# A change to a kernel

A Trainium2 kernel in raw Bass. Each change is traced through the code before it is run; then its result is given, and at the end why.

## The inputs

From the reference program:

~~~python
D_MODEL = 1024
BATCH = 1
SEQ = 256
DEPTH = 1
GRID_W = 64
CTX_LEN = 256
EPS = 1e-6
RET_HEADS = 4
RET_QK_DIM = 128
RET_V_DIM = 256
RET_QK_WIDTH = RET_HEADS * RET_QK_DIM
RET_V_WIDTH = RET_HEADS * RET_V_DIM
RET_CHUNK = 128
ROPE_BASE = 10000.0
HY_WIDTH = 512
HY_SHORT = 3
HY_POS_DIM = 33
HY_BANDS = (HY_POS_DIM - 1) // 2
HY_FFN = 64
HY_DECAY_TARGET = 1e-2
HY_FAST_PCT = 0.3
HY_SLOW_PCT = 1.5
N_GROUPS = 4
EXPERTS_PER_GROUP = 8
N_EXPERTS = N_GROUPS * EXPERTS_PER_GROUP
TOP_K = 2
EXPERT_HIDDEN = 512
MOE_BLOCK = 128
IN_WIDTH = 2 * RET_QK_WIDTH + 2 * RET_V_WIDTH + 3 * HY_WIDTH + 2 * D_MODEL
IN_SPLITS = (RET_QK_WIDTH, 2 * RET_QK_WIDTH, 2 * RET_QK_WIDTH + RET_V_WIDTH, 2 * RET_QK_WIDTH + 2 * RET_V_WIDTH, 2 * RET_QK_WIDTH + 2 * RET_V_WIDTH + 3 * HY_WIDTH, 2 * RET_QK_WIDTH + 2 * RET_V_WIDTH + 3 * HY_WIDTH + D_MODEL)
DEPTH_2 = 2
GROUP_W = D_MODEL // N_GROUPS
HEAD_DIM = 64
N_HEADS = GROUP_W // HEAD_DIM
NA_WIN_ROWS = 8
NA_WIN_COLS = 16
def setup_inputs(seed=0):
    out = dict(first_inputs(seed))
    for name, value in second_inputs(seed + 1).items():
        if name != "x":
            out[name + "_2"] = value
    return out
def setup_inputs(seed=0):
    import zlib
    import numpy as np
    out = dict(_drawn_inputs(seed))
    spreads = {}
    factors = {'norm1_g': 3.118,
     'norm2_g': 2.702,
     'b_in': 4.908,
     'hy_conv_b': 6.227,
     'hy_ffn_b1': 8.0,
     'hy_ffn_freq': 7.681,
     'hy_ffn_b2': 8.0,
     'router_group_b': 8.0,
     'router_expert_b': 7.102,
     'norm1_g_2': 8.0,
     'norm2_g_2': 4.669,
     'na_rpb_2': 59.807,
     'sgu_ln_g_2': 8.0,
     'sgu_ln_b_2': 8.0,
     'sgu_b_2': 8.0,
     'diff_lq1_2': 8.0,
     'diff_lk1_2': 8.0,
     'diff_lq2_2': 8.0,
     'diff_lk2_2': 8.0,
     'diff_subln_g_2': 64.0,
     'final_g_2': 9.064}
    for name, (base, spread) in spreads.items():
        noise = np.random.default_rng([zlib.crc32(name.encode()), seed]).standard_normal(out[name].shape)
        drawn = base * np.exp(spread * noise) if base else spread * noise
        out[name] = jnp.asarray(drawn.astype(out[name].dtype))
    for name, factor in factors.items():
        out[name] = (out[name] * factor).astype(out[name].dtype)
    return out
~~~

## The kernel

This version passes the check below. Parts that the changes do not touch are left out, as marked.

~~~python
from contextlib import ExitStack, contextmanager
import math
import numpy as np
import concourse.bass as bass
from concourse import mybir
F32 = mybir.dt.float32
ALU = mybir.AluOpType
ACT = mybir.ActivationFunctionType
AX_X = mybir.AxisListType.X
P = 128
D = 1024
DT = D // P
T = 256
TT = T // P
# ... lines 15 to 25 left out
GROUPS = 4
PER_GROUP = 8
EXPERTS = GROUPS * PER_GROUP
HIDDEN = 512
HT = HIDDEN // P
CAP = 32
QUAD = 4
QUADS = EXPERTS // QUAD
IN_W = 2 * QK_W + 2 * V_W + 3 * HY + 2 * D
LAYERS = 2
GW = 256
HD = 64
# ... lines 38 to 56 left out
    out, at = {}, 0
# ... lines 58 to 61 left out
def build(nc, a, out):
    ctx = ExitStack()
    with ctx:
        def sem(name):
            return ctx.enter_context(nc.semaphore(name))
        def sb(name, shape, scope=ctx):
            return scope.enter_context(nc.sbuf_tensor(name, shape, F32))
        bank = [ctx.enter_context(nc.psum_tensor(f"bank{i}", [P, 512], F32)) for i in range(8)]
# ... lines 70 to 79 left out
        at = {}
# ... lines 81 to 171 left out
        def load_ahead(sp, last, upto=None):
# ... lines 173 to 182 left out
        sems = {"act_order": sem("act_order"), "dve_order": sem("dve_order")}
# ... lines 184 to 186 left out
        def S(name):
            if name not in sems:
                if spare:
                    sems[name] = spare.pop()
                else:
                    sems[name] = sem(f"signal{made[0]}")
                    made[0] += 1
                counts[name] = 0
            return sems[name]
        @contextmanager
        def stage():
            with nc.Block() as block:
                if retired:
                    @block.gpsimd
                    def _(pool):
                        for s in retired:
                            pool.sem_clear(s)
                yield block
            settled.update(freed)
            spare.extend(retired)
            retired.clear()
            for name in [n for n in sems if not n.endswith("_order")]:
                retired.append(sems.pop(name))
        def in_turn(eng, order):
            def step(ins, name=order):
                s = S(name)
                ins.then_inc(s, 1)
                counts[name] += 1
                eng.wait_ge(s, counts[name])
            return step
        def all_of(eng, *instructions, order="dve_order"):
            for ins in instructions:
                ins.then_inc(sems[order], 1)
                counts[order] += 1
            eng.wait_ge(sems[order], counts[order])
        col_at, n_cols = offsets(COLS)
        row_at, n_rows = offsets(ROWS)
        row2_at, n_rows2 = offsets(ROWS2)
# ... lines 225 to 229 left out
        xT = sb("xT", [P, DT, T])
        cT = sb("cT", [P, DT, T])
        hT = sb("hT", [P, DT, 2 * T])
        tmp = sb("tmp", [P, DT, 2 * T])
        conds = sb("conds", [P, DT, 4])
        cond_pair = sb("cond_pair", [P, 2, DT, 32])
        ones = sb("ones", [P, P])
        eps = sb("eps", [P, 1])
        rstd = sb("rstd", [P, 2 * T])
        mods = [sb(f"mod{i}", [P, 48, 2]) for i in range(1 + LAYERS)]
        mod = mods[0]
        gain = sb("gain", [P, DT, 2])
        base = sb("base", [P, n_base])
        router_b = sb("router_b", [P, GROUPS + EXPERTS])
        ident = base[:, 0:P]
        def C0(name, n=None):
            o, w = base_at[name]
            return base[:, o:o + (w if n is None else n)]
        def col(name, i=0, n=1):
            return cols[:, col_at[name][0] + i:col_at[name][0] + i + n]
# ... lines 250 to 278 left out
            def act(self, act, c):
                act.wait_ge(S(self.chunk), c + 1)
                if c >= self.depth:
                    act.wait_ge(S(self.turns), c - self.depth + 1)
                nc.scalar.copy(self.part[c % self.depth], self.sums[c % self.depth][:, :]).then_inc(S(self.parted), 1)
            def dve(self, dve, c):
                for n in ([c - 1] if c >= 1 else []) + ([c] if c == len(self.jobs) - 1 else []):
                    dve.wait_ge(S(self.turns), n + 1)
                    sums = self.turned[n % self.depth][:, :].rearrange("p (j g c) -> p j c g", j=4, g=4)[:, :, 0:2, :]
                    nc.vector.tensor_reduce(self.jobs[n][1], sums, AX_X, ALU.add).then_inc(S(self.added), 1)
            def load(self, sp):
                load_ahead(sp, self.jobs[-1][0])
        def four_of(name, mod, first, pair):
            first_chunk = at[name][0]
            where = at[name] if isinstance(at[name], list) else [first_chunk + n for n in range(4)]
            return [(where[n], mod[:, 4 * (first + n):4 * (first + n) + 4, :], pair) for n in range(4)]
        def add_ada_bias(mod, lo, hi, bias):
            return nc.vector.tensor_tensor(mod[:, lo:hi, :], mod[:, lo:hi, :],
                                           bias.rearrange("p (i a) -> p i a", a=1).to_broadcast([P, hi - lo, 2]), ALU.add)
# ... lines 298 to 305 left out
        def biased(dst, b, func=ACT.Identity):
            return ("s", lambda e, p: e.activation(dst, p, func, bias=b))
        x_tokens = lambda k: hT[:, k, 0:T]
        xs, cs = slice(0, T), slice(T, 2 * T)
        with ExitStack() as b1:
# ... lines 311 to 333 left out
            with ExitStack() as br:
# ... lines 335 to 338 left out
                with ExitStack() as qkv:
# ... lines 340 to 497 left out
                        def _(sp):
                            sp.dma_start(hy_w1, a["hy_w1"]).then_inc(S("mlp_loaded"), 16)
                            sp.dma_start(feats, a["feats"]).then_inc(S("mlp_loaded"), 16)
                            sp.dma_start(hy_w2, a["hy_w2"]).then_inc(S("mlp_loaded"), 16)
                            sp.dma_start(hy_vec, a["hy_vec"]).then_inc(S("mlp_loaded"), 16)
                            load_ahead(sp, -1, 1)
                            sp.dma_start(xT[:, :, :], a["xT"]).then_inc(S("x_loaded"), 16)
                            load_ahead(sp, -1, ADA0)
                            load_ahead(sp, at["ada"][0], in0[0] + 1)
                            sp.dma_start(cT[:, :, :], a["ctxT"]).then_inc(S("ctx_loaded"), 16)
                            sp.dma_start(c1[:, :], a["const1"]).then_inc(S("const_loaded"), 16)
                            sp.dma_start(rows[:, 0:QK_W + V_W], a["rows"][:, 0:QK_W + V_W].to_broadcast([P, QK_W + V_W]))\
                                .then_inc(S("rows_loaded"), 16)
                            sp.dma_start(early[:, 0:2 * 512], a["early"][:, 0:2 * 512]).then_inc(S("early_loaded"), 16)
                            load_ahead(sp, max(t[0] for t in tiles))
# ... lines 513 to 555 left out
                                all_of(dve, *[nc.vector.tensor_scalar(D_of(h), two_tiles(E1("after")), log_g[:, h:h + 1], None,
                                                                      ALU.mult) for h in range(HEADS)])
# ... lines 558 to 711 left out
                    with stage() as block:
# ... lines 713 to 839 left out
                        def _(sp):
                            load_ahead(sp, at["ret_o"][0] + 1)
                            sp.wait_ge(S("mix_tile"), MIX)
                            sp.dma_start(cT[:, :, :], a["ctx2T"]).then_inc(S("ctx_loaded"), 16)
                            load_ahead(sp, at["out"][0] + 1)
                        @block.vector
                        def _(dve):
# ... lines 847 to 950 left out
                        def _(act):
# ... lines 952 to 956 left out
                            for t in range(TT):
                                act.wait_ge(S("z_turned"), t + 1)
                                nc.scalar.copy(zt[:, t, :], bank[4 + t][:, :]).then_inc(S("zt_ready"), 1)
                            ada.act(act, 0)
                            for n in range(2 * HEADS):
# ... lines 962 to 964 left out
                                nc.scalar.copy(ST[:, n, :], bank[4 + n % 2][:, 0:VD]).then_inc(S("state_out"), 1)
                            ada.act(act, 1)
                            for n in range(4):
                                act.wait_ge(S("z_spec"), n + 1)
                                nc.scalar.copy((ZR, ZR, ZS, ZS)[n][:, n % 2, :], bank[n][:, :]).then_inc(S("z_spec_out"), 1)
# ... lines 970 to 977 left out
                            for h in range(HEADS):
# ... lines 979 to 982 left out
                                nc.scalar.copy(src, bank[h][:, :].rearrange("p (a t) -> p a t", a=2)).then_inc(S("ret_out"), 1)
# ... lines 984 to 996 left out
                            for i in range(4):
                                act.wait_ge(S("out_added"), i + 1)
                                nc.scalar.activation(tmp[:, i, cs], xT[:, i, :], ACT.Square).then_inc(S("x_sq"), 1)
# ... lines 1000 to 1002 left out
                            for k in range(DT):
                                act.wait_ge(S("ctx_unit"), k + 1)
                                nc.scalar.activation(hT[:, k, cs], hT[:, k, cs], ACT.Identity, bias=mods[1][:, k, 1:2])
                                if k % 2 == 1:
                                    i = 4 + k // 2
                                    act.wait_ge(S("out_added"), i + 1)
                                    nc.scalar.activation(tmp[:, i, cs], xT[:, i, :], ACT.Square).then_inc(S("x_sq"), 1)
# ... lines 1010 to 1012 left out
        with ExitStack() as b2:
            c2 = sb("c2", [P, n_c2], b2)
            sgu_b = sb("sgu_b", [P, LAYERS, 2, P], b2)
            sgu_w = sb("sgu_w", [P, LAYERS, 4, P], b2)
# ... lines 1017 to 1019 left out
            rows2 = sb("rows2", [P, n_rows2], b2)
            weight = sb("weight", [P, TT, EXPERTS], b2)
            chosen = sb("chosen", [P, TT, EXPERTS], b2)
            over = sb("over", [P, TT, EXPERTS], b2)
            flag = sb("flag", [P, 1], b2)
            flag_i = b2.enter_context(nc.sbuf_tensor("flag_i", [P, 1], mybir.dt.int32))
# ... lines 1026 to 1029 left out
            def row2(name, i=0, n=None):
                o, w = row2_at[name]
                return rows2[:, o + i:o + i + (w if n is None else n)]
            def C2(name, i=0, n=None):
                o, w = c2_at[name]
                return c2[:, o + i:o + i + (w if n is None else n)]
            lam_init = [0.8 - 0.6 * math.exp(-0.3 * l) for l in range(LAYERS)]
            beside_experts = b2.enter_context(ExitStack())
            work = sb("ctx_work", [P, 16, T], beside_experts)
# ... lines 1039 to 1073 stand in the diff
            prob = [work[:, 10:12, :], work[:, 0:2, :]]
            probT = work[:, 12:16, :].rearrange("p (m j) t -> p m j t", m=2)
            sq_c = work[:, 0:8, :]
            yT_c = tmp[:, 0:4, :].rearrange("p a (b t) -> p (a b) t", t=T)
            spec_c = tmp[:, 4:6, :]
            lnsq_c = tmp[:, 6, :].rearrange("p (n c) -> p n c", n=TT)
# ... lines 1080 to 1109 left out
            def ctx_pe(pe, g, i):
# ... lines 1111 to 1182 left out
            def ctx_act(act, g, i):
# ... lines 1184 to 1227 left out
            def ctx_dve(dve, g, i):
                tt, ts = nc.vector.tensor_tensor, nc.vector.tensor_scalar
# ... lines 1230 to 1326 left out
            def attend_dve(dve, s):
                if s < UNITS:
                    for m in range(2):
                        dve.wait_ge(K("score"), 2 * s + m + 1)
                        nc.vector.tensor_reduce(stat[:, s % 2, 0, m:m + 1], score_bank(s, m),
                                                AX_X, ALU.min).then_inc(K("max"), 1)
# ... lines 1333 to 1381 left out
            def ctx_act_beside(act, g, n):
# ... lines 1383 to 1389 left out
                if g == 5 and n == 3:
                    act.wait_ge(K("dsum"), 1)
                    nc.scalar.activation(dsq_c, bank[4][:, :], ACT.Sqrt, bias=eps[:, 0:1]).then_inc(K("droot"), 1)
# ... lines 1393 to 1396 left out
                if g == CTX_FF1 - 1 and n == 2:
                    for k in range(DT):
                        act.wait_ge(K("n2_unit"), k + 1)
                        nc.scalar.activation(hT[:, k, cs], hT[:, k, cs], ACT.Identity, bias=mods[1][:, 24 + k, 1:2])\
                            .then_inc(K("h2"), 1)
            def ctx_dve_beside(dve, g, n):
# ... lines 1403 to 1413 left out
                if g == CTX_FF1 - 1 and n == 1:
                    all_of(dve, nc.vector.scalar_tensor_tensor(
                        out=gain[:, :, 1:2], in0=mods[1][:, 32:40, 1:2], scalar=1.0,
                        in1=col("norm2_g_2", 0, 8).rearrange("p (k a) -> p k a", a=1), op0=ALU.add, op1=ALU.mult))
                    dve.wait_ge(K("n2_root"), 1)
                    all_of(dve, nc.vector.reciprocal(rstd[:, cs], rstd[:, cs]))
                    for k in range(DT):
# ... lines 1421 to 1584 stand in the diff
                    return {1: (0, 1), 3: (2, 3)}.get(i, ())
                with stage() as block:
                    @block.tensor
                    def _(pe):
# ... lines 1589 to 1626 left out
                        def scatter(q, half_d):
                            if half_d == 0:
                                pe.wait_ge(S("moe_y"), 2 * q + 2)
                                pe.wait_ge(S("moe_rows"), 2 * min(q + 1, QUADS - 1) + 2)
                            for k in range(4 * half_d, 4 * half_d + 4):
                                if k >= 4 and k % 2 == 0:
                                    pe.wait_ge(S("moe_added"), DT * q + k - 2)
                                mm = pe.matmul(side[(k // 2) % 2][:, (k % 2) * T:(k % 2 + 1) * T], yb[:, k * P:(k + 1) * P],
# ... lines 1635 to 1640 stand in the diff
                                ctx_pe(pe, 3 * q, i)
                                if q >= 1 and i < 2:
                                    scatter(q - 1, i)
                                if q < QUADS:
# ... lines 1645 to 1658 left out
                            for i in range(4):
# ... lines 1660 to 1662 left out
                                if i == 1 and q + 1 < QUADS:
# ... lines 1664 to 1666 left out
                                for n in pieces_after(i):
                                    down_piece(q, n)
# ... lines 1669 to 1680 stand in the diff
                                ctx_act(act, 3 * q, i)
                                if q < QUADS:
                                    for n in pieces_after(i):
                                        ctx_act_beside(act, 3 * q, n)
                            if q == QUADS:
# ... lines 1686 to 1692 left out
                            for i in range(4):
                                ctx_act(act, 3 * q + 2, i)
                                if i == 0:
                                    act.wait_ge(S("moe_turn"), q + 1)
                                    nc.scalar.copy(hidT, four(up[0])).then_inc(S("moe_hidT"), 1)
# ... lines 1698 to 1702 left out
                            nc.scalar.copy(yb[:, 0:512], up[1][:, :]).then_inc(S("moe_y"), 1)
                    @block.vector
                    def _(dve):
                        def rows(q):
                            dve.wait_ge(S("moe_gather"), 2 * q + 2)
                            nc.vector.tensor_copy(rowsT[:, 4:8, :], four(side[1])).then_inc(S("moe_rows"), 1)
                        def add(q, half_d):
                            for k in range(4 * half_d, 4 * half_d + 4):
                                dve.wait_ge(S("moe_scatter"), DT // 2 * q + k // 2 + 1)
                                nc.vector.scalar_tensor_tensor(out=xT[:, k, :],
# ... lines 1713 to 1718 stand in the diff
                                ctx_dve(dve, 3 * q, i)
                                if q >= 1 and i < 2:
                                    add(q - 1, i)
                                if q < QUADS:
# ... lines 1723 to 1740 left out
                            nc.vector.tensor_copy(yb[:, 512:1024], up[0][:, :]).then_inc(S("moe_y"), 1)
            beside_experts.close()
            with ExitStack() as s:
# ... lines 1744 to 1753 left out
                with stage() as block:
                    ov_pe, ov_load = S("over_pe"), S("over_loaded")
                    @block.sync
                    def _(sp):
                        with if_over(sp):
                            with sp.Fori(0, QUADS) as q:
                                for x in range(QUAD):
                                    sp.wait_ge(ov_pe, (q * QUAD + x) * STEPS + 1)
                                    for m in range(3):
                                        dst = w2_all if m == 2 else w13[:, m, :]
                                        v = a[EXPERT_W[m]][bass.ds(q, 1), :, :, x * HIDDEN:(x + 1) * HIDDEN]
                                        sp.dma_start(dst.rearrange("p (n c) -> p n c", n=8),
                                                     v.rearrange("a n p c -> p (a n) c")).then_inc(ov_load, 16)
                    @block.tensor
                    def _(pe):
# ... lines 1769 to 1800 left out
                    def _(act):
                        with if_over(act):
                            with act.Fori(0, QUADS) as q:
                                for x in range(QUAD):
                                    e = q * QUAD + x
                                    act.wait_ge(ov_pe, e * STEPS + 2)
                                    nc.scalar.copy(wrow[:, :], bank[4][:, 0:T]).then_inc(S("over_row"), 1)
                                    for h in range(HT):
                                        act.wait_ge(ov_pe, e * STEPS + (3 + h))
                                        act.wait_ge(S("over_hid"), e * HT + (h + 1))
                                        nc.scalar.activation(silu[:, h % 2, :], bank[6 + h % 2][:, 0:T], ACT.Silu)\
                                            .then_inc(S("over_act"), 1)
                    @block.vector
                    def _(dve):
# ... lines 1815 to 1837 left out
            W = sb("second_work", [P, FT, T], second)
# ... lines 1839 to 1849 left out
            ada_part = [W[:, i:i + 2, :].rearrange("p a t -> p (a t)") for i in (28, 30)]
# ... lines 1851 to 1882 left out
            with stage() as block:
                @block.tensor
                def _(pe):
                    def in_tile(l, n):
# ... lines 1887 to 1900 left out
                        dst = in_bank(l, n)[:, 0:T]
# ... lines 1902 to 2100 left out
                def _(sp):
                    def load_biases(l):
                        for h in range(HEADS):
                            for r in range(4):
                                sp.dma_start(biases[(r % 2) * GRID_W:(r % 2 + 1) * GRID_W, 2 * h + r // 2, :],
                                             a["rpb"][l, h, :, 7 - r:11 - r, :].rearrange("q i c -> q (i c)"))\
                                    .then_inc(S("biases_loaded"), 16)
                    load_biases(0)
                    load_ahead(sp, at["ff1_0"][0] - 1)
                    sp.wait_ge(S("exp"), 2 * UNITS)
                    load_biases(1)
                    load_ahead(sp, at["ff2_1"][0] + 15)
                    store(sp)
# ... lines 2114 to 2415 left out
    ident = np.eye(P, dtype=f32)
# ... lines 2417 to 2420 left out
        part = u // (2 * n_freq)
        v = u % (2 * n_freq)
        first = v < n_freq
# ... lines 2424 to 2461 left out
    c2 = {
        "swap": swap2, "cos": cos2, "sin": sin2,
        "token_dft": tile(np.concatenate([np.cos(a1), np.sin(a1)], 1)),
        "channel_dft": np.concatenate([blk(np.cos(a2)), -blk(np.sin(a2))], 1),
        "window": np.where(inside, 0.0, -1e30), "head_mean": np.kron(np.eye(2), np.ones((HD, HD))) / HD,
    }
# ... lines 2468 to 2483 left out
    base, const1, early, const2, feats = constants()
# ... lines 2485 to 2500 left out
    sgu_b = x["sgu_b_2"].reshape(LAYERS, 2, 2, P).transpose(2, 0, 1, 3)
# ... lines 2502 to 2529 left out
~~~

## The check

Each version is built for the chip and then run in the instruction-level simulator with its race detector on. The run must end, and the outputs must be finite and agree with the reference within bounds. A version can fail by a data race, a semaphore race, a deadlock, NaN or inf, wrong values, a read of memory that it has not written, or a refusal by the build. The simulator fills memory that was never written with NaN and refuses most reads of bytes that still belong to an earlier tile. The race detector takes semaphore waits and drains, with what follows from them, as order. Queue order serves between TensorE's matmuls and transposes, except in the row-tile case below; on another engine it does not order a compute instruction's write after an earlier compute instruction's read, whatever the distance. It also counts as data races, when nothing orders them, two engines on one PSUM bank and 32-partition quadrant, reads included; two matmuls from different row tiles of one tiling mode into one bank and quadrant; and two Pool instructions in which different Q7 cores both read or both write the same 16 partitions, the cores being counted from each operand's start partition. A wait on an engine's compute instruction covers its earlier compute instructions. Most reads of SBUF or PSUM bytes last written under another tensor's name are refused, padding included.

## Change 1, to the kernel above

~~~diff
--- before.py
+++ after.py
@@ -1039,35 +1039,11 @@
             stat = sb("ctx_stat", [P, 2, 3, 2], beside_experts)
             lnst_c = sb("ctx_lnst", [P, TT, 2], beside_experts)
             gl_c = sb("ctx_gl", [P, 1], beside_experts)
-            routing = beside_experts.enter_context(ExitStack())
-            router = sb("router", [P, DT, GROUPS + EXPERTS], routing)
             kept = {}
             def K(name):
                 if name not in kept:
                     kept[name] = sem("ctx_" + name)
                 return kept[name]
-            with stage() as block:
-                @block.vector
-                def _(dve):
-                    all_of(dve, nc.vector.reciprocal(rstd[:, xs], rstd[:, xs]))
-                    for k in range(DT):
-                        nc.vector.scalar_tensor_tensor(out=hT[:, k, xs], in0=xT[:, k, :], scalar=gain[:, k, 0:1],
-                                                       in1=rstd[:, xs], op0=ALU.mult, op1=ALU.mult)\
-                            .then_inc(S("n2_unit"), 1)
-                @block.scalar
-                def _(act):
-                    for k in range(DT):
-                        act.wait_ge(S("n2_unit"), k + 1)
-                        nc.scalar.activation(hT[:, k, xs], hT[:, k, xs], ACT.Identity, bias=mods[0][:, 24 + k, 0:1])
-                @block.sync
-                def _(sp):
-                    sp.dma_start(router[:, :, :], a["router_w"]).then_inc(K("router"), 16)
-                    sp.dma_start(rows2[:, :], a["rows2"].to_broadcast([P, n_rows2])).then_inc(K("tables"), 16)
-                    sp.dma_start(c2[:, :], a["const2"]).then_inc(K("tables"), 16)
-                    for h in range(2):
-                        sp.dma_start(sgu_b[h * HD:(h + 1) * HD, :, :, :], a["sgu_b"][h:h + 1].to_broadcast([HD, LAYERS, 2, P]))\
-                            .then_inc(K("tables"), 16)
-                    sp.dma_start(sgu_w[:, :, :, :], a["sgu_wT"]).then_inc(K("tables"), 16)
             IN_TILE, OUT_TILE, FF1_TILE, FF2_TILE = 0, 18, 26, 58
             aT_c, naq_c, dfq_c = work[:, 0:2, :], work[:, 2:4, :], work[:, 4:6, :]
             su_c, sv_c = work[:, 6:8, :], work[:, 8:10, :]
@@ -1421,164 +1397,31 @@
                         nc.vector.scalar_tensor_tensor(out=hT[:, k, cs], in0=cT[:, k, :], scalar=gain[:, k, 1:2],
                                                        in1=rstd[:, cs], op0=ALU.mult, op1=ALU.mult)\
                             .then_inc(K("n2_unit"), 1)
-            with ExitStack() as s:
-                L = sb("L", [P, TT, GROUPS + EXPERTS], s)
-                small = sb("small", [P, TT, 16], s)
-                wide4 = [sb(f"wide4_{i}", [P, TT, GROUPS], s) for i in range(3)]
-                wide32 = [sb(f"wide32_{i}", [P, TT, EXPERTS], s) for i in range(4)]
-                ada = Modulations(four_of("ada2_router", mods[1], 8, 1), bank[2:4], bank[4:6], [tmp[:, 0, :], tmp[:, 1, :]],
-                                  ident)
-                with stage() as block:
-                    @block.tensor
-                    def _(pe):
-                        pe.wait_ge(K("router"), 16)
-                        for t in range(TT):
-                            for k in range(DT):
-                                mm = pe.matmul(bank[t][:, 0:36], hT[:, k, t * P:(t + 1) * P], router[:, k, :],
-                                               start=k == 0, stop=k == DT - 1)
-                            mm.then_inc(S("logits"), 1)
-                        for n in range(4):
-                            ada.pe(pe, n)
-                        for n in range(4):
-                            ctx_pe(pe, -1, n)
-                    @block.sync
-                    def _(sp):
-                        ada.load(sp)
-                        sp.wait_ge(K("tables"), 80)
-                    @block.scalar
-                    def _(act):
-                        do = in_turn(act, "act_order")
-                        act.wait_ge(S("group_shifted"), 1)
-                        do(nc.scalar.activation(wide4[2][:, :, :], wide4[0][:, :, :], ACT.Exp), "group_exp")
-                        for n in range(4):
-                            ada.act(act, n)
-                        act.wait_ge(S("top_gap"), 1)
-                        do(nc.scalar.activation(small[:, :, 6:7], small[:, :, 5:6], ACT.Exp), "gap_exp")
-                        for n in range(4):
-                            ctx_act(act, -1, n)
-                    @block.vector
-                    def _(dve):
-                        do = in_turn(dve, "dve_order")
-                        tt, ts = nc.vector.tensor_tensor, nc.vector.tensor_scalar
-                        sc = lambda i: small[:, :, i:i + 1]
-                        w4 = lambda x: x.to_broadcast([P, TT, GROUPS])
-                        w32 = lambda x: x.to_broadcast([P, TT, EXPERTS])
-                        iota = lambda n: C0("iota", n).rearrange("p (a e) -> p a e", a=1).to_broadcast([P, TT, n])
-                        reduce = nc.vector.tensor_reduce
-                        def first_where_max(x, best, first, hot, hot2, n, wn):
-                            do(reduce(best, x, AX_X, ALU.max))
-                            do(tt(hot, x, wn(best), ALU.is_equal))
-                            do(ts(hot, hot, -100.0, 100.0, ALU.mult, ALU.add))
-                            do(tt(hot2, hot, iota(n), ALU.add))
-                            do(reduce(first, hot2, AX_X, ALU.min))
-                            do(tt(hot, hot2, wn(first), ALU.is_equal))
-                        for t in range(TT):
-                            dve.wait_ge(S("logits"), t + 1)
-                            do(tt(L[:, t, :], bank[t][:, 0:36], router_b[:, :], ALU.add))
-                        g = L[:, :, 0:GROUPS]
-                        first_where_max(g, sc(0), sc(1), wide4[1][:, :, :], wide4[2][:, :, :], GROUPS, w4)
-                        do(tt(wide4[0][:, :, :], g, w4(sc(0)), ALU.subtract), "group_shifted")
-                        dve.wait_ge(S("group_exp"), 1)
-                        do(reduce(sc(2), wide4[2][:, :, :], AX_X, ALU.add))
-                        do(nc.vector.reciprocal(sc(2), sc(2)))
-                        one1, one2, E, U = [w[:, :, :] for w in wide32]
-                        for t in range(TT):
-                            do(nc.vector.tensor_copy(U[:, t, :].rearrange("p (g e) -> p g e", g=GROUPS),
-                                                     wide4[1][:, t, :].rearrange("p (g a) -> p g a", a=1)
-                                                     .to_broadcast([P, GROUPS, PER_GROUP])))
-                        ada.dve(dve, 1)
-                        do(tt(E, L[:, :, GROUPS:GROUPS + EXPERTS], U, ALU.mult))
-                        do(ts(U, U, 1e30, -1e30, ALU.mult, ALU.add))
-                        do(tt(E, E, U, ALU.add))
-                        first_where_max(E, sc(3), sc(1), one1, U, EXPERTS, w32)
-                        ada.dve(dve, 2)
-                        do(ts(U, one1, -2e30, None, ALU.mult))
-                        do(tt(E, E, U, ALU.add))
-                        first_where_max(E, sc(4), sc(1), one2, U, EXPERTS, w32)
-                        do(tt(sc(5), sc(4), sc(3), ALU.subtract), "top_gap")
-                        ada.dve(dve, 3)
-                        dve.wait_ge(S("gap_exp"), 1)
-                        do(ts(sc(7), sc(6), 1.0, None, ALU.add))
-                        do(nc.vector.reciprocal(sc(7), sc(7)))
-                        do(tt(sc(7), sc(7), sc(2), ALU.mult))
-                        do(tt(sc(8), sc(7), sc(6), ALU.mult))
-                        do(tt(chosen[:, :, :], one1, one2, ALU.add))
-                        do(tt(one1, one1, w32(sc(7)), ALU.mult))
-                        do(tt(one2, one2, w32(sc(8)), ALU.mult))
-                        do(tt(weight[:, :, :], one1, one2, ALU.add))
-                        dve.wait_ge(S("ada_added"), 4)
-                        add_ada_bias(mods[1], 16, 48, col("ada_b_2", 16, 32))
-            routing.close()
             NS = QUAD * CAP
             with ExitStack() as s:
                 h_tok = sb("h_tok", [P, TT, D], s)
                 pick = sb("pick", [P, TT, EXPERTS * CAP], s)
                 spread = sb("spread", [P, QUADS, T], s)
-                with ExitStack() as s3:
-                    rank = sb("rank", [P, TT, EXPERTS], s3)
-                    picked_w = tmp[:, 0:4, :].rearrange("p (t a) c -> p t (a c)", t=TT)
-                    with stage() as block:
-                        @block.tensor
-                        def _(pe):
-                            for n in range(4):
-                                t, h = divmod(n, 2)
-                                for j in range(4):
-                                    mm = pe.transpose(bank[n][:, j * P:(j + 1) * P], hT[:, 4 * h + j, t * P:(t + 1) * P],
-                                                      ident)
-                                mm.then_inc(S("tok_turned"), 1)
-                            pe.matmul(bank[4][:, 0:32], C0("before"), chosen[:, 0, :], start=True, stop=True)
-                            pe.matmul(bank[4][:, 32:64], ones[:, :], chosen[:, 0, :], start=True, stop=False)
-                            pe.matmul(bank[4][:, 32:64], C0("before"), chosen[:, 1, :], start=False, stop=True)
-                            pe.matmul(bank[4][:, 64:96], ones[:, :], chosen[:, 0, :], start=True, stop=False)
-                            pe.matmul(bank[4][:, 64:96], ones[:, :], chosen[:, 1, :], start=False, stop=True)\
-                                .then_inc(S("ranked"), 1)
-                            pe.wait_ge(S("picked"), 1)
-                            for n in range(QUADS // 2):
-                                if n >= 3:
-                                    pe.wait_ge(S("spread_out"), n - 2)
-                                for j in range(2):
-                                    for t in range(TT):
-                                        mm = pe.transpose(bank[5 + n % 3][:, j * T + t * P:j * T + (t + 1) * P],
-                                                          picked_w[:, t, (2 * n + j) * NS:(2 * n + j + 1) * NS], ident)
-                                mm.then_inc(S("spread_turned"), 1)
-                        @block.scalar
-                        def _(act):
-                            for n in range(4):
-                                act.wait_ge(S("tok_turned"), n + 1)
-                                nc.scalar.copy(h_tok[:, n // 2, (n % 2) * 512:(n % 2 + 1) * 512], bank[n][:, :])
-                            for n in range(QUADS // 2):
-                                act.wait_ge(S("spread_turned"), n + 1)
-                                nc.scalar.copy(spread[:, 2 * n:2 * n + 2, :],
-                                               bank[5 + n % 3][:, :].rearrange("p (j t) -> p j t", j=2))\
-                                    .then_inc(S("spread_out"), 1)
-                        @block.vector
-                        def _(dve):
-                            do = in_turn(dve, "dve_order")
-                            tt, ts = nc.vector.tensor_tensor, nc.vector.tensor_scalar
-                            dve.wait_ge(S("ranked"), 1)
-                            r = rank[:, :, :]
-                            do(nc.vector.scalar_tensor_tensor(out=r, in0=bank[4][:, 0:64].rearrange("p (t e) -> p t e", t=TT),
-                                                              scalar=1.0, in1=chosen[:, :, :], op0=ALU.add, op1=ALU.mult))
-                            do(ts(r, r, -1.0, None, ALU.add))
-                            do(ts(over[:, :, :], r, float(CAP), None, ALU.is_ge))
-                            do(tt(over[:, :, :], over[:, :, :], weight[:, :, :], ALU.mult))
-                            do(nc.vector.tensor_reduce(flag[:, :], bank[4][:, 64:96], AX_X, ALU.max))
-                            do(ts(flag[:, :], flag[:, :], float(CAP), None, ALU.is_gt))
-                            do(nc.vector.tensor_copy(flag_i[:, :], flag[:, :]))
-                            for t in range(TT):
-                                dst = pick[:, t, :].rearrange("p (e c) -> p e c", c=CAP)
-                                w = picked_w[:, t, :].rearrange("p (e c) -> p e c", c=CAP)
-                                row_no = C0("iota").rearrange("p (a c) -> p a c", a=1).to_broadcast([P, EXPERTS, CAP])
-                                per_e = lambda x: x[:, t, :].rearrange("p (e a) -> p e a", a=1).to_broadcast([P, EXPERTS, CAP])
-                                do(tt(dst, row_no, per_e(rank), ALU.is_equal))
-                                i = tt(w, dst, per_e(weight), ALU.mult)
-                                do(i, "picked") if t == 1 else do(i)
                 rowsT = sb("rowsT", [P, DT, NS], s)
                 hid = sb("moe_hidden", [P, HIDDEN], s)
                 hidT = hid[:, :].rearrange("p (h c) -> p h c", h=HT)
                 yb = sb("yb", [P, D], s)
                 up = bank[0:2]
                 side = bank[2:4]
+                router = yb[:, 0:DT * (GROUPS + EXPERTS)].rearrange("p (k n) -> p k n", n=GROUPS + EXPERTS)
+                slots = rowsT[:, :, :].rearrange("p k c -> p (k c)")
+                def scratch(at, *shape):
+                    n = math.prod(shape)
+                    return slots[:, at:at + n].rearrange("p (t c) -> p t c", t=TT)
+                L = scratch(0, TT, GROUPS + EXPERTS)
+                small = scratch(72, TT, 16)
+                wide4 = [scratch(104 + 8 * i, TT, GROUPS) for i in range(3)]
+                wide32 = [scratch(128 + 64 * i, TT, EXPERTS) for i in range(4)]
+                rank = scratch(384, TT, EXPERTS)
+                picked_w = tmp[:, 0:4, :].rearrange("p (t a) c -> p t (a c)", t=TT)
+                logits = tmp[0:GROUPS + EXPERTS, 4, 0:T]
+                ada = Modulations(four_of("ada2_router", mods[1], 8, 1), bank[2:4], bank[4:6], [tmp[:, 0, :], tmp[:, 1, :]],
+                                  ident)
                 def four(b):
                     return b[:, :].rearrange("p (k c) -> p k c", k=4)
                 def pieces_after(i):
@@ -1635,6 +1478,54 @@
                                                spread[:, q, :], start=True, stop=True)
                                 if k % 2 == 1:
                                     mm.then_inc(S("moe_scatter"), 1)
+                        ada.pe(pe, 0)
+                        ada.pe(pe, 1)
+                        pe.wait_ge(S("router_loaded"), 16)
+                        for k in range(DT):
+                            pe.wait_ge(S("h"), k + 1)
+                            mm = pe.matmul(bank[0][0:GROUPS + EXPERTS, 0:T], router[:, k, :], hT[:, k, xs], start=k == 0,
+                                           stop=k == DT - 1)
+                        mm.then_inc(S("logits"), 1)
+                        ada.pe(pe, 2)
+                        pe.wait_ge(S("logits_out"), 1)
+                        for t in range(TT):
+                            mm = pe.transpose(bank[1][:, t * 36:(t + 1) * 36], logits[:, t * P:(t + 1) * P], ident[0:36, 0:36])
+                        mm.then_inc(S("logits_turned"), 1)
+                        ada.pe(pe, 3)
+                        for n in range(4):
+                            t, h = divmod(n, 2)
+                            if n == 1:
+                                pe.wait_ge(S("logits_read"), TT)
+                            if n >= 2:
+                                pe.wait_ge(S("ada_part"), 4)
+                            for j in range(4):
+                                mm = pe.transpose(bank[n][:, j * P:(j + 1) * P], hT[:, 4 * h + j, t * P:(t + 1) * P], ident)
+                            mm.then_inc(S("tok_turned"), 1)
+                        for n in range(2):
+                            ctx_pe(pe, -1, n)
+                        pe.wait_ge(S("ada_added"), 4)
+                        pe.wait_ge(S("chosen"), 1)
+                        pe.matmul(bank[4][:, 0:32], C0("before"), chosen[:, 0, :], start=True, stop=True)
+                        pe.matmul(bank[4][:, 32:64], ones[:, :], chosen[:, 0, :], start=True, stop=False)
+                        pe.matmul(bank[4][:, 32:64], C0("before"), chosen[:, 1, :], start=False, stop=True)
+                        pe.matmul(bank[4][:, 64:96], ones[:, :], chosen[:, 0, :], start=True, stop=False)
+                        pe.matmul(bank[4][:, 64:96], ones[:, :], chosen[:, 1, :], start=False, stop=True)\
+                            .then_inc(S("ranked"), 1)
+                        for n in range(2, 4):
+                            ctx_pe(pe, -1, n)
+                        pe.wait_ge(S("flagged"), 1)
+                        for n in range(QUADS // 2):
+                            pe.wait_ge(S("picked"), n // 2 + 1)
+                            if n >= 2:
+                                pe.wait_ge(S("spread_out"), n - 1)
+                            for j in range(2):
+                                for t in range(TT):
+                                    mm = pe.transpose(bank[4 + n % 2][:, j * T + t * P:j * T + (t + 1) * P],
+                                                      picked_w[:, t, (2 * n + j) * NS:(2 * n + j + 1) * NS], ident)
+                            mm.then_inc(S("spread_turned"), 1)
+                        pe.wait_ge(S("tok_out"), 4)
+                        pe.wait_ge(S("spread_out"), QUADS // 2)
+                        pe.wait_ge(K("tables"), 80)
                         gather(0)
                         for q in range(QUADS + 1):
                             for i in range(4):
@@ -1669,12 +1560,44 @@
                                     ctx_pe_beside(pe, 3 * q + 2, n)
                     @block.sync
                     def _(sp):
+                        sp.dma_start(rows2[:, :], a["rows2"].to_broadcast([P, n_rows2])).then_inc(K("tables"), 16)
+                        sp.dma_start(c2[:, :], a["const2"]).then_inc(K("tables"), 16)
+                        for h in range(2):
+                            sp.dma_start(sgu_b[h * HD:(h + 1) * HD, :, :, :],
+                                         a["sgu_b"][h:h + 1].to_broadcast([HD, LAYERS, 2, P])).then_inc(K("tables"), 16)
+                        sp.dma_start(sgu_w[:, :, :, :], a["sgu_wT"]).then_inc(K("tables"), 16)
                         load_ahead(sp, expert_end - 1)
                     @block.scalar
                     def _(act):
                         def rows(q):
                             act.wait_ge(S("moe_gather"), 2 * q + 1)
                             nc.scalar.copy(rowsT[:, 0:4, :], four(side[0])).then_inc(S("moe_rows"), 1)
+                        act.dma_start(router[:, :, :], a["router_w"]).then_inc(S("router_loaded"), 16)
+                        do = in_turn(act, "act_order")
+                        for k in range(DT):
+                            act.wait_ge(S("n2_unit"), k + 1)
+                            nc.scalar.activation(hT[:, k, xs], hT[:, k, xs], ACT.Identity, bias=mods[0][:, 24 + k, 0:1])\
+                                .then_inc(S("h"), 1)
+                        ada.act(act, 0)
+                        ada.act(act, 1)
+                        act.wait_ge(S("logits"), 1)
+                        nc.scalar.copy(logits, bank[0][0:GROUPS + EXPERTS, 0:T]).then_inc(S("logits_out"), 1)
+                        ada.act(act, 2)
+                        act.wait_ge(S("group_shifted"), 1)
+                        do(nc.scalar.activation(wide4[2], wide4[0], ACT.Exp), "group_exp")
+                        ada.act(act, 3)
+                        for n in range(4):
+                            act.wait_ge(S("tok_turned"), n + 1)
+                            nc.scalar.copy(h_tok[:, n // 2, (n % 2) * 512:(n % 2 + 1) * 512], bank[n][:, :])\
+                                .then_inc(S("tok_out"), 1)
+                        act.wait_ge(S("top_gap"), 1)
+                        do(nc.scalar.activation(small[:, :, 6:7], small[:, :, 5:6], ACT.Exp), "gap_exp")
+                        for n in range(4):
+                            ctx_act(act, -1, n)
+                        for n in range(QUADS // 2):
+                            act.wait_ge(S("spread_turned"), n + 1)
+                            nc.scalar.copy(spread[:, 2 * n:2 * n + 2, :],
+                                           bank[4 + n % 2][:, :].rearrange("p (j t) -> p j t", j=2)).then_inc(S("spread_out"), 1)
                         rows(0)
                         for q in range(QUADS + 1):
                             for i in range(4):
@@ -1713,6 +1636,81 @@
                                                                in0=side[(k // 2) % 2][:, (k % 2) * T:(k % 2 + 1) * T],
                                                                scalar=mods[0][:, 40 + k, 0:1], in1=xT[:, k, :],
                                                                op0=ALU.mult, op1=ALU.add).then_inc(S("moe_added"), 1)
+                        do = in_turn(dve, "dve_order")
+                        tt, ts = nc.vector.tensor_tensor, nc.vector.tensor_scalar
+                        sc = lambda i: small[:, :, i:i + 1]
+                        w4 = lambda x: x.to_broadcast([P, TT, GROUPS])
+                        w32 = lambda x: x.to_broadcast([P, TT, EXPERTS])
+                        iota = lambda n: C0("iota", n).rearrange("p (a e) -> p a e", a=1).to_broadcast([P, TT, n])
+                        reduce = nc.vector.tensor_reduce
+                        def first_where_max(x, best, first, hot, hot2, n, wn):
+                            do(reduce(best, x, AX_X, ALU.max))
+                            do(tt(hot, x, wn(best), ALU.is_equal))
+                            do(ts(hot, hot, -100.0, 100.0, ALU.mult, ALU.add))
+                            do(tt(hot2, hot, iota(n), ALU.add))
+                            do(reduce(first, hot2, AX_X, ALU.min))
+                            do(tt(hot, hot2, wn(first), ALU.is_equal))
+                        do(nc.vector.reciprocal(rstd[:, xs], rstd[:, xs]))
+                        for k in range(DT):
+                            nc.vector.scalar_tensor_tensor(out=hT[:, k, xs], in0=xT[:, k, :], scalar=gain[:, k, 0:1],
+                                                           in1=rstd[:, xs], op0=ALU.mult, op1=ALU.mult)\
+                                .then_inc(S("n2_unit"), 1)
+                        ada.dve(dve, 1)
+                        dve.wait_ge(S("logits_turned"), 1)
+                        for t in range(TT):
+                            do(tt(L[:, t, :], bank[1][:, t * 36:(t + 1) * 36], router_b[:, :], ALU.add), "logits_read")
+                        g = L[:, :, 0:GROUPS]
+                        first_where_max(g, sc(0), sc(1), wide4[1], wide4[2], GROUPS, w4)
+                        do(tt(wide4[0], g, w4(sc(0)), ALU.subtract), "group_shifted")
+                        ada.dve(dve, 2)
+                        one1, one2, E, U = wide32
+                        for t in range(TT):
+                            do(nc.vector.tensor_copy(U[:, t, :].rearrange("p (g e) -> p g e", g=GROUPS),
+                                                     wide4[1][:, t, :].rearrange("p (g a) -> p g a", a=1)
+                                                     .to_broadcast([P, GROUPS, PER_GROUP])))
+                        do(tt(E, L[:, :, GROUPS:GROUPS + EXPERTS], U, ALU.mult))
+                        do(ts(U, U, 1e30, -1e30, ALU.mult, ALU.add))
+                        do(tt(E, E, U, ALU.add))
+                        first_where_max(E, sc(3), sc(1), one1, U, EXPERTS, w32)
+                        do(ts(U, one1, -2e30, None, ALU.mult))
+                        do(tt(E, E, U, ALU.add))
+                        first_where_max(E, sc(4), sc(1), one2, U, EXPERTS, w32)
+                        do(tt(chosen[:, :, :], one1, one2, ALU.add), "chosen")
+                        do(tt(sc(5), sc(4), sc(3), ALU.subtract), "top_gap")
+                        ada.dve(dve, 3)
+                        dve.wait_ge(S("group_exp"), 1)
+                        do(reduce(sc(2), wide4[2], AX_X, ALU.add))
+                        do(nc.vector.reciprocal(sc(2), sc(2)))
+                        dve.wait_ge(S("ranked"), 1)
+                        do(nc.vector.scalar_tensor_tensor(out=rank, in0=bank[4][:, 0:64].rearrange("p (t e) -> p t e", t=TT),
+                                                          scalar=1.0, in1=chosen[:, :, :], op0=ALU.add, op1=ALU.mult))
+                        do(ts(rank, rank, -1.0, None, ALU.add))
+                        per_e = lambda x: x.rearrange("p (e a) -> p e a", a=1).to_broadcast([P, EXPERTS, CAP])
+                        row_no = C0("iota").rearrange("p (a c) -> p a c", a=1).to_broadcast([P, EXPERTS, CAP])
+                        for t in range(TT):
+                            do(tt(pick[:, t, :].rearrange("p (e c) -> p e c", c=CAP), row_no, per_e(rank[:, t, :]), ALU.is_equal))
+                        dve.wait_ge(S("gap_exp"), 1)
+                        do(ts(sc(7), sc(6), 1.0, None, ALU.add))
+                        do(nc.vector.reciprocal(sc(7), sc(7)))
+                        do(tt(sc(7), sc(7), sc(2), ALU.mult))
+                        do(tt(sc(8), sc(7), sc(6), ALU.mult))
+                        do(tt(one1, one1, w32(sc(7)), ALU.mult))
+                        do(tt(one2, one2, w32(sc(8)), ALU.mult))
+                        do(tt(weight[:, :, :], one1, one2, ALU.add))
+                        do(nc.vector.tensor_reduce(flag[:, :], bank[4][:, 64:96], AX_X, ALU.max), "flagged")
+                        for h in range(2):
+                            for t in range(TT):
+                                e = slice(h * EXPERTS // 2, (h + 1) * EXPERTS // 2)
+                                part = lambda x: x[:, t, :].rearrange("p (e c) -> p e c", c=CAP)[:, e, :]
+                                i = tt(part(picked_w), part(pick), per_e(weight[:, t, :])[:, e, :], ALU.mult)
+                            i.then_inc(S("picked"), 1)
+                        do(ts(over[:, :, :], rank, float(CAP), None, ALU.is_ge))
+                        do(tt(over[:, :, :], over[:, :, :], weight[:, :, :], ALU.mult))
+                        do(ts(flag[:, :], flag[:, :], float(CAP), None, ALU.is_gt))
+                        do(nc.vector.tensor_copy(flag_i[:, :], flag[:, :]))
+                        dve.wait_ge(S("ada_added"), 4)
+                        do(add_ada_bias(mods[1], 16, 48, col("ada_b_2", 16, 32)))
+                        dve.wait_ge(K("tables"), 80)
                         rows(0)
                         for q in range(QUADS + 1):
                             for i in range(4):
~~~

### Trace

1. Hunks in order.
 - Hunk 1 removes the norm/table stage and tensor `router`.
 - Hunk 2 removes the router stage and the rank stage. `L`, `small`, `wide4`, `wide32`, `rank` become slices of `rowsT`; `router` becomes a slice of `yb`; `logits` is `tmp[0:36, 4, 0:T]`.
 - Hunk 3 (PE) puts adaLN chunks, transposed logits (bank 0), turns into bank 1, token turns in banks 0-3, ranks in bank 4 and spread turns in banks 4-5 ahead of `gather(0)`.
 - Hunk 4 (SP/ACT) moves the table DMAs into the stage, and ACT gains the router DMA and all its copies before `rows(0)`.
 - Hunk 5 (DVE) puts the whole routing computation before `rows(0)`.

2. Slices. `rowsT` is [P, 8, 128], 1024 columns. L is 0:72, small 72:104, wide4 104:128, wide32 128:384, rank 384:448. These are disjoint. `router` takes 8*36 = 288 of the 1024 columns of `yb`. Every read is under the name it was written with. Several tensors disappear.

3. Is the router read after its DMA? PE has `pe.wait_ge(S("router_loaded"), 16)`, the full count of one DMA. Later writes of `yb` copy expert results from `up`, made by PE after the logits matmuls, so that reuse is ordered.

4. Logits. The output is bank 0, partitions 0:36, 256 columns: 1 KiB, inside one bank. hT units go DVE, then ACT (`n2_unit` k+1), then PE (`h` k+1), for k = 0, 4, 7 alike. ACT copies to `logits`, PE waits `logits_out` 1, and transposes [36,128] with a 36x36 identity into [128,36] at columns 0 and 36. DVE reads bank 1 after `logits_turned`. Token turn 0 overwrites bank 0 after the earlier `logits_out` wait; turn 1 waits `logits_read` 2, which the two named `do` calls reach. Both bank reuses hold.

5. Token turns 2 and 3 use banks 2 and 3, the adaLN sums. PE waits `ada_part` 4. The name held by `self.parted` is in lines left out; taken as that name, ACT's fourth copy out of the sums is covered.

6. Could the merged order block? ACT's third adaLN copy follows `logits_out`, and its fourth follows `group_exp`; `group_shifted` needs only `logits_turned`, which PE signals before `ada.pe(pe, 3)`. DVE's `ada.dve(dve, 2)` retires job 1 and `ada.dve(dve, 3)` retires jobs 2 and 3, giving `ada_added` 4. `chosen` and `top_gap` precede the latter and need nothing from it. PE then makes `ranked`; DVE had `group_exp` already, and ACT gives `gap_exp` before its context units. No cycle appears in the printed lines.

7. Bank 4 carries ranks. PE writes after `ada_added` 4, so DVE has finished reading the turned adaLN there. Spread turns wait `flagged` 1, and the flag reduce follows the rank read on DVE with waits between. For spread n = 0, 1 the banks are 4, 5; n = 2 waits `spread_out` 1 and n = 3 waits 2. Each bank has been emptied.

8. `picked_w` covers tmp 0:4, and the adaLN parts sit in tmp 0 and 1. DVE passed `ada.dve(dve, 3)`, which waits for turns 4, so PE's reads are done. `picked` becomes 1 after h = 0 for both t, and 2 after h = 1. PE asks 1 for n = 0, 1 and 2 for n = 2, 3. The halves match: quads 0-3 are experts 0-15.

9. Tables: five DMAs give 80. PE and DVE wait 80, and ACT reaches `rows(0)` only through a PE signal issued after that wait. Closed for what follows `rows(0)`; the context units at -1 had no table wait on ACT or PE before either, since SP alone waited 80 during that stage.

10. Is the scratch in `rowsT` free when rows are copied? ACT's `rows(0)` writes `rowsT[:, 0:4, :]`, columns 0:512, hence all of L through rank. Its only gate is `act.wait_ge(S("moe_gather"), 1)`. PE issues `gather(0)` after `tok_out` 4, `spread_out` 4 and tables 80. `spread_out` 4 traces back to `picked` 2, which DVE increments at the h = 1, t = 1 multiply.

11. What does DVE still read after that? The next line is `do(ts(over[:, :, :], rank, float(CAP), None, ALU.is_ge))`, reading columns 384:448, row k = 3 of `rowsT`. The increment for `picked` 2 belongs to the earlier multiply, so it covers nothing later on DVE.

12. Could an omitted wait inside `gather` close this? Between the `over` read and DVE's own `rows(0)`, DVE increments only `dve_order` through `do`. DVE's `rows(0)` itself waits `moe_gather` 2, so no DVE signal after it can gate `gather(0)`. The helper's unseen lines would need to wait on `dve_order`, whose waits all appear on DVE. ACT's own path has `top_gap` and `spread_turned`, both derived from events earlier than the `over` read.

13. In the old code `rank` was its own tensor and the stage end separated its last read from `rowsT`'s first write; that separation is gone. The Trainium skill's overview says engines run in parallel and synchronize only through semaphores, so being usually early is no order. In time DVE probably reads rank long before ACT writes, because four spread turns and a gather intervene; values would likely be right.

14. DVE's own `rows(0)` writes `rowsT[:, 4:8, :]`, columns 512:1024, clear of the scratch. Other scratch readers (one1, one2, small) precede `picked` and are covered.

15. Weighing: no certain hang, shape refusal or NaN was found. The write of `rowsT[:, 3, 0:64]` by ACT against DVE's read of `rank` for `over` has no ordering chain on any schedule, so the race detector should report it. The forecast is a data race in SBUF.

Verdict before the run: it fails with a data race (chance of passing: 9 in 100).

### Result

The version failed with a data race.

~~~text
RaceCondition: Single-core race (core 0)
WRITE(rowsT) without proper synchronization with prior op READ(rowsT) which is DVE instruction #351, but this WRITE is only synchronized with DVE instructions through #350.
Prior Instruction I-5667 : DVE TensorScalarPtr out=[dt.float32@over_set:[[64, 128], [1, 64]]] in=[dt.float32@rowsT_set+384:[[1024, 128], [1, 64]], 32] op0=AluOpType.is_ge reverse0=False op1=AluOpType.bypass reverse1=False apply_transpose=False is_tensor_scalar_addr=False is_scalar_tensor_tensor=False is_tensor_tensor_scan=False negate_second_output=False  update:S[dve_order]++1
Current Instruction I-5260 : ACT TensorCopy wait:S[signal35]>=1 out=[dt.float32@rowsT_set:[[1024, 128], [1, 512]]] in=[dt.float32@bank2_set:[[512, 128], [1, 512]]]  update:S[signal34]++1
~~~

## Trying a fix

Step 11 found this. DVE #351 is the `is_ge` read at `rowsT+384`; ACT's `rows(0)` write, waiting for signal35, is ordered only through #350. The read needs to precede the `picked` multiplies, whose second increment reaches ACT; an extra semaphore would only add a wait.

~~~diff
--- before.py
+++ after.py
@@ -1698,4 +1698,5 @@
                         do(tt(one2, one2, w32(sc(8)), ALU.mult))
                         do(tt(weight[:, :, :], one1, one2, ALU.add))
+                        do(ts(over[:, :, :], rank, float(CAP), None, ALU.is_ge))
                         do(nc.vector.tensor_reduce(flag[:, :], bank[4][:, 64:96], AX_X, ALU.max), "flagged")
                         for h in range(2):
@@ -1705,5 +1706,4 @@
                                 i = tt(part(picked_w), part(pick), per_e(weight[:, t, :])[:, e, :], ALU.mult)
                             i.then_inc(S("picked"), 1)
-                        do(ts(over[:, :, :], rank, float(CAP), None, ALU.is_ge))
                         do(tt(over[:, :, :], over[:, :, :], weight[:, :, :], ALU.mult))
                         do(ts(flag[:, :], flag[:, :], float(CAP), None, ALU.is_gt))
~~~

The last DVE read of the `rowsT` scratch now comes before `picked` reaches 2, and that count leads through the spread turns, `spread_out` and `gather(0)` to ACT's write. The instruction needs only `rank`, already complete, and no semaphore count or space changes. The remaining risk is a second race that this one hid, likely in the context helpers left out, which share `tmp` and `work`. Chance of passing: 84 in 100.

The patched version passed the check.

The run confirms that the race is gone and that no second one was hidden; the patched version was not run on a chip. It cures the fault with no new wait. In exchange `flagged` and `picked` come one DVE instruction later. "The read needs to precede the `picked` multiplies" is too strong: a place before the last multiply, or a signal after the read that ACT awaits, would do. The forecast's second race was a guess at left-out lines.

## Why change 1 failed

The deciding rule comes from the check's text and the message: a wait on an engine's compute instruction covers it and its earlier compute instructions, never later ones. In the earlier kernel a stage end protected the last read of `rank`, which was its own tensor.

By the Trainium skill's rule in step 13, a chip has the same hazard: a late DVE read would take gathered rows for ranks and spoil `over`. With this timing the read is likely early; not run.

The trace in hindsight. The forecast was right, and steps 10 to 12 decided it with the exact pair.

Two side claims are false.
- Step 6, "`group_shifted` needs only `logits_turned`": DVE also passes `ada.dve(dve, 1)` first, which waits for `turns` 1.
- Step 13, "four spread turns and a gather intervene": after `picked` 2 only the groups n = 2 and n = 3 remain, since n = 0 and 1 ask for `picked` 1.

Step 5 rested on an unseen name, as it said. Steps 6, 7 and 9 also lean on left-out lines of the context units, and step 12 on unseen lines of `gather`. The message settles step 12: no unseen wait ordered the ACT write after the read. The simulator's pass of the patched version, which keeps those other lines, found no fault in them.

To carry over. When scratch tensors become slices of a buffer written later and a stage boundary goes away, find each engine's last use of each slice and check that the signal chain to the new writer starts at that use or, where it is a compute instruction, at a later compute instruction or drain of that engine, not one instruction before.
